# A change to a kernel

A Trainium2 kernel in Tile. Each change is traced through the code before it is run; then its result is given, and at the end why.

## The inputs

From the reference program:

~~~python
D_MODEL = 1024
BATCH = 1
SEQ = 1024
DEPTH = 1
HEAD_DIM = 64
N_ATTN_HEADS = 8
N_KV_GROUPS = 2
HEADS_PER_GROUP = N_ATTN_HEADS // N_KV_GROUPS
ATTN_WIDTH = N_ATTN_HEADS * HEAD_DIM
CONV_WIDTH = D_MODEL - ATTN_WIDTH
KV_WIDTH = N_KV_GROUPS * HEAD_DIM
N_BRANCH = 3
CMP_BLOCK = 32
CMP_STRIDE = 16
CMP_HIDDEN = 4 * HEAD_DIM
SEL_BLOCK = 64
SEL_TOPK = 16
WINDOW = 512
Q_BLOCK = 128
CONV_K = 3
D_FF = 4 * D_MODEL
IN_WIDTH = ATTN_WIDTH + 6 * KV_WIDTH + N_BRANCH * N_ATTN_HEADS + 3 * CONV_WIDTH
EPS = 1e-6
NEG = -1e30
FORCE_BONUS = 1e4
kernel_name = "nsa_shortconv_hymba_trunk"
_drawn_inputs = setup_inputs
def setup_inputs(seed: int = 0) -> dict:
    key = jax.random.key(seed)
    ks = jax.random.split(key, 16)
    f32 = jnp.float32
    def nrm(k, shape, scale):
        return jax.random.normal(k, shape, f32) * scale
    return {
        'x': nrm(ks[0], (BATCH, SEQ, D_MODEL), 1.0),
        'g_mix_norm': 1.0 + nrm(ks[1], (DEPTH, D_MODEL), 0.02),
        'w_in': nrm(ks[2], (DEPTH, D_MODEL, IN_WIDTH), D_MODEL ** -0.5),
        'g_q': 1.0 + nrm(ks[3], (DEPTH, HEAD_DIM), 0.02),
        'g_k': 1.0 + nrm(ks[4], (DEPTH, N_BRANCH, HEAD_DIM), 0.02),
        'pe_cmp': nrm(ks[5], (DEPTH, 2, CMP_BLOCK, HEAD_DIM), 0.1),
        'w_cmp1': nrm(ks[6], (DEPTH, 2, CMP_BLOCK * HEAD_DIM, CMP_HIDDEN), (CMP_BLOCK * HEAD_DIM) ** -0.5),
        'b_cmp1': nrm(ks[7], (DEPTH, 2, CMP_HIDDEN), 0.01),
        'w_cmp2': nrm(ks[8], (DEPTH, 2, CMP_HIDDEN, HEAD_DIM), CMP_HIDDEN ** -0.5),
        'b_cmp2': nrm(ks[9], (DEPTH, 2, HEAD_DIM), 0.01),
        'conv_w': nrm(ks[10], (DEPTH, CONV_K, CONV_WIDTH), CONV_K ** -0.5),
        'g_out': 1.0 + nrm(ks[11], (DEPTH, D_MODEL), 0.02),
        'w_o': nrm(ks[12], (DEPTH, D_MODEL, D_MODEL), (2 * DEPTH * D_MODEL) ** -0.5),
        'g_ffn_norm': 1.0 + nrm(ks[13], (DEPTH, D_MODEL), 0.02),
        'w_up': nrm(ks[14], (DEPTH, D_MODEL, D_FF), D_MODEL ** -0.5),
        'w_down': nrm(ks[15], (DEPTH, D_FF, D_MODEL), (2 * DEPTH * D_FF) ** -0.5),
    }
def setup_inputs(seed=0):
    import zlib
    import numpy as np
    out = dict(_drawn_inputs(seed))
    spreads = {}
    factors = {'g_mix_norm': 2.831,
     'g_q': 8.0,
     'g_k': 8.0,
     'b_cmp1': 8.0,
     'b_cmp2': 8.0,
     'g_out': 4.544,
     'g_ffn_norm': 4.103}
    for name, (base, spread) in spreads.items():
        noise = np.random.default_rng([zlib.crc32(name.encode()), seed]).standard_normal(out[name].shape)
        drawn = base * np.exp(spread * noise) if base else spread * noise
        out[name] = __import__('jax').numpy.asarray(drawn.astype(out[name].dtype))
    for name, factor in factors.items():
        out[name] = (out[name] * factor).astype(out[name].dtype)
    return out
~~~

## The kernel

This version passes the check below. Parts that the changes do not touch are left out, as marked.

~~~python
import heapq
from contextlib import ExitStack
import numpy as np
import concourse.bass as bass
import concourse.tile as tile
from concourse import mybir
from concourse._compat import with_exitstack
F32 = mybir.dt.float32
F32R = mybir.dt.float32r
BF16 = mybir.dt.bfloat16
AF = mybir.ActivationFunctionType
ALU = mybir.AluOpType
AX = mybir.AxisListType
PSUM = bass.MemoryType.PSUM
DRAM = bass.MemoryType.DRAM
P = 128
T = 1024
D = 1024
NT = T // P
KD = D // P
H = 8
G = 2
R = H // G
HD = 64
AW = H * HD
CW = D - AW
# ... lines 27 to 32 left out
QUADS = ((0, 1, 2, 3), (4, 5, 6, 7))
# ... lines 34 to 39 left out
C_KV = AW
C_GATE = AW + 6 * G * HD
C_CONV = C_GATE + 3 * H
# ... lines 43 to 59 left out
    left, right = (side(s) for s in pattern.split("->"))
# ... lines 61 to 77 left out
    def rearrange(self, pattern, **sizes):
        split, order, merged = axes(pattern, self.shadow.shape, sizes)
        s = self.shadow.reshape(split).transpose(order).view()
        s.shape = merged
        return self.step(s, lambda a: a.rearrange(pattern, **sizes))
    def bitcast(self, dt):
        return self.step(self.shadow, lambda a: a.bitcast(dt))
    def unsqueeze(self, k):
        return self.step(np.expand_dims(self.shadow, k), lambda a: a.unsqueeze(k))
    def to_broadcast(self, shape):
        return self.step(np.broadcast_to(self.shadow, shape), lambda a: a.to_broadcast(shape))
# ... lines 89 to 114 left out
        self.base, self.bases, self.raw, self.port, self.plus = None, [], set(), False, 0.0
# ... lines 116 to 123 left out
class Plan:
# ... lines 125 to 144 left out
    def pool(self, **kw):
        outer = self
        class Pool:
            def __enter__(self):
                self.bases, self.real, self.bufs = [], None, kw.get("bufs", 1)
                self.name, self.dram = kw["name"], kw.get("space") == DRAM
                self.psum = kw.get("space") == PSUM
                self.node = outer.pool_node(self.enter)
                return self
            def enter(self):
                self.real_pool = outer.tc.tile_pool(**kw)
                self.real = self.real_pool.__enter__()
            def __exit__(self, *a):
                if outer.done:
                    self.real_pool.__exit__(None, None, None)
                else:
                    n = outer.pool_node(lambda: self.real_pool.__exit__(None, None, None))
                    for b in self.bases:
                        n.preds.update(x.k for x in b.nodes + [b.node])
                    self.bases = None
            def tile(self, shape, dtype, name, tag=None, bufs=None):
                k = dict(name=name)
                if tag is not None:
                    k["tag"] = tag
                if bufs is not None:
                    k["bufs"] = bufs
                b = Base(self, shape, dtype, k)
                ring = outer.rings.setdefault((id(self), tag or name), [bufs or self.bufs])
                b.ring, b.node = ring, outer.node(None, [self.node])
                b.node.base = b
                if len(ring) > 1:
                    b.node.preds.add(ring[-1].node.k)
                ring.append(b)
                outer.bases.append(b)
                self.bases.append(b)
                def make():
                    b.tile = self.real.tile(shape, dtype, **k)
                b.node.do.append(make)
                return View(b, b.shadow, ())
        return Pool()
# ... lines 185 to 190 left out
    def op(self, name, engine, method, a, kw):
        views = [("" if i else "out", v) for i, v in enumerate(a)] + list(kw.items())
        views = [(k, v) for k, v in views if isinstance(v, View)]
        preds, raw, touched = set(), set(), []
# ... lines 195 to 241 left out
    follow = ()
# ... lines 243 to 290 left out
    def schedule(self, weight=lambda n: -.03 * n.k, rings=True):
# ... lines 292 to 341 left out
        while True:
# ... lines 343 to 358 left out
            for e in names:
                if ready[e]:
                    t = free[e]
                elif wait[e]:
# ... lines 363 to 441 left out
def trunk_layer(ctx, tc, x, g_mix_norm, w_in, g_q, g_k, pe_cmp, w_cmp1, b_cmp1, w_cmp2, b_cmp2,
                conv_w, g_out, w_o, g_ffn_norm, w_up, w_down, out):
    plan = Plan(tc)
# ... lines 445 to 449 left out
    conv_w, w_o, w_up, w_down = conv_w[0], w_o[0], w_up[0], w_down[0]
    def pool(stack, name, bufs=1, side=None, space=None):
        kw = {}
        if side is not None:
            kw["side"] = side
        if space is not None:
            kw["space"] = space
        return stack.enter_context(plan.pool(name=name, bufs=bufs, reuse_waits="tile", **kw))
    def tt(eng, o, a, b, op):
        eng.tensor_tensor(o, a, b, op=op)
    def copy_act(o, i, scale=1.0):
        nc.scalar.activation(o, i, AF.Copy, scale=scale)
# ... lines 462 to 464 left out
    def mm3(ps, ah, al, bh, bl, first, last, **kw):
        nc.tensor.matmul(ps, ah, bh, start=first, stop=False, **kw)
        nc.tensor.matmul(ps, ah, bl, start=False, stop=False, **kw)
        nc.tensor.matmul(ps, al, bh, start=False, stop=last, **kw)
    def dup(ap):
        return ap.unsqueeze(1).to_broadcast([P, 2, HD])
    cst = pool(ctx, "cst")
    st = pool(ctx, "st", bufs=3)
    ident = cst.tile([P, P], F32, name="ident")
    nc.gpsimd.memset(ident, 0.0)
    nc.gpsimd.affine_select(out=ident, in_=ident, pattern=[[-1, P]], compare_op=ALU.not_equal, fill=1.0, base=0,
                            channel_multiplier=1)
    mhalf = cst.tile([P, H], F32, name="mhalf")
# ... lines 478 to 481 left out
    nc.scalar.activation(warm, ones, AF.Exp)
    cols = cst.tile([P, 68], F32, name="cols")
    gates = cst.tile([P, NT, G, 3, R], F32, name="gates")
    rconv = cst.tile([P, NT], F32, name="rconv")
    rffn = cst.tile([P, NT], F32, name="rffn")
    qscale = cst.tile([P, H], F32, name="qscale")
    for h in range(H):
        nc.gpsimd.memset(qscale[:, h:h + 1], 0.125 * 2.0 ** (h + 1))
    G_MIX, G_FFN, G_OUT, CONV0, PE0 = 0, 8, 16, 24, 36
    def rsqrt(o, ss, n, scale):
        t = st.tile([P, n], F32, name="rs_t", tag=f"rs{n}")
        nc.vector.tensor_scalar(t, ss, scale, EPS, op0=ALU.mult, op1=ALU.add)
        nc.gpsimd.tensor_tensor(o, t, mhalf[:, :n], op=ALU.pow)
    yacc = {}
    dram = pool(ctx, "dram", space=DRAM)
    kv_d = dram.tile([T, 2 * G * HD], F32, name="kv_d")
# ... lines 498 to 524 stand in the diff
        if alloc is None:
            raw = wp.tile(shape, F32, name="w_raw", bufs=2)
            hi, lo = wp.tile(shape, F32R, name="w_hi"), wp.tile(shape, F32R, name="w_lo")
        else:
            raw, hi, lo = alloc(shape)
        nc.sync.dma_start(raw, src)
        if gcol is None:
            copy_act(hi, raw)
            tt(lo_eng or nc.gpsimd, lo, raw, hi.bitcast(F32), ALU.subtract)
        else:
            for j in range(shape[1]):
                c = cols[:, gcol + j:gcol + j + 1]
                copy_act(hi[:, j], raw[:, j], scale=c)
                nc.vector.scalar_tensor_tensor(lo[:, j], raw[:, j], c, hi[:, j].bitcast(F32),
                                               op0=ALU.mult, op1=ALU.subtract)
        return hi, lo
    wiv = w_in.rearrange("(k p) n -> p k n", p=P)
    def w_chunk(c0, n, lo_eng=None):
        return [w_piece(wiv[:, 2 * j:2 * j + 2, c0:c0 + n], [P, 2, n], gcol=G_MIX + 2 * j)
                for j in range(4)]
    with ExitStack() as a:
        xp = pool(a, "xp", bufs=2, side="right")
        xts = [xp.tile([P, D], F32, name="xt", tag="xt", bufs=8) for _ in range(NT)]
        plan.plus = 100.0
        nc.sync.dma_start(xts[0], x2d[0:P])
        plan.plus = 50.0
# ... lines 551 to 556 left out
        plan.plus = 0.0
        tp = psB.tile([P, 512], F32, name="tp", tag="tr", bufs=3)
        nc.tensor.transpose(tp[:, :68], rows, ident[:68, :68])
        nc.vector.tensor_copy(cols, tp[:, :68])
        def norm_in(tb):
            xt = xts[tb]
            junk = xp.tile([P, D], BF16, name="junk", tag="junk", bufs=1)
            ss = st.tile([P, 1], F32, name="ss")
            nc.scalar.activation(junk, xt, AF.Square, accum_out=ss)
            ri = st.tile([P, 1], F32, name="ri")
            rsqrt(ri, ss, 1, 1.0 / D)
            nc.vector.tensor_scalar(xt, xt, ri, None, op0=ALU.mult)
            for half in range(2):
                tp = psB.tile([P, 4, P], F32, name="tp", tag="tr", bufs=3)
                for j in range(4):
                    k = half * 4 + j
                    nc.tensor.transpose(tp[:, j], xt[:, k * P:(k + 1) * P], ident)
                d = (slice(None), slice(half * 4, half * 4 + 4), slice((tb % 4) * P, (tb % 4 + 1) * P))
                split_psum(hTh[tb // 4][d], hTl[tb // 4][d], tp)
        nc.sync.dma_start(xts[1], x2d[P:2 * P])
        norm_in(0)
        kv_pieces = w_chunk(C_KV, 512)
        for tb in range(2, NT):
            last = nc.sync.dma_start(xts[tb], x2d[tb * P:(tb + 1) * P])
            if tb == 5:
                plan.follow = (last,)
# ... lines 583 to 588 stand in the diff
        pss = [psB.tile([P, 512], F32, name="zp", tag="mm") for _ in tbs]
        for j, (wh, wl) in enumerate(pieces):
            for ps, tb in zip(pss, tbs):
                t = slice((tb % 4) * P, (tb % 4 + 1) * P)
                for i in range(2):
                    k = 2 * j + i
                    mm3(ps[:, :n], hTh[tb // 4][:, k, t], hTl[tb // 4][:, k, t], wh[:, i], wl[:, i],
                        k == 0, k == KD - 1)
# ... lines 597 to 605 stand in the diff
            nc.vector.tensor_reduce(ss, sq.rearrange("p (g d) -> p g d", g=G), axis=AX.X, op=ALU.add)
            ri = st.tile([P, G], F32, name="kri")
            rsqrt(ri, ss, G, 1.0 / HD)
            for g in range(G):
# ... lines 610 to 630 stand in the diff
        plan.follow = ()
        def compress_steps():
            for kv in range(2):
                yield
                ch = cp.tile([P, 16, HD], F32, name="ch")
                for g in range(G):
                    c0 = kv * G * HD + g * HD
                    nc.sync.dma_start(ch[g * 64:(g + 1) * 64],
                                      kv_d[:, c0:c0 + HD].rearrange("(i p) d -> i p d", p=16))
                A = {}
                for half in range(2):
                    A[half] = (cp.tile([P, 8, P], F32R, name=f"ah{half}"), cp.tile([P, 8, P], F32R, name=f"al{half}"))
                for q4 in range(2):
                    yield
                    tp = psB.tile([P, 4, P], F32, name="tp", tag="tr", bufs=3)
                    for j in range(4):
# ... lines 647 to 653 stand in the diff
                        ah, al = A[half]
                        n = P - half
                        d = slice(q4 * 4, q4 * 4 + 4)
                        copy_act(ah[:, d, :n], raw[:, :, half:])
                        tt(nc.gpsimd, al[:, d, :n], raw[:, :, half:], ah[:, d, :n].bitcast(F32), ALU.subtract)
                for half in range(2):
                    if half:
                        for a_ in A[half]:
# ... lines 662 to 677 stand in the diff
                nc.scalar.activation(th, th, AF.Tanh, scale=GELU_C)
                nc.vector.tensor_scalar(hx, hx, 0.5, None, op0=ALU.mult)
                nc.vector.scalar_tensor_tensor(hx, th, 1.0, hx, op0=ALU.add, op1=ALU.mult)
                yield
# ... lines 682 to 699 stand in the diff
                    rsqrt(ri, ss, 1, 1.0 / HD)
                    nc.vector.scalar_tensor_tensor(kcn.rearrange("p (a d) -> p a d", a=2), dup(kc), ri,
                                                   dup(gk_bc[:, 0]), op0=ALU.mult, op1=ALU.mult)
                else:
                    for g in range(G):
                        cps = psB.tile([P, 512], F32, name="cps", tag="mm")
# ... lines 706 to 730 stand in the diff
            nc.scalar.activation(sq, z, AF.Square)
            ss = st.tile([P, H], F32, name="qss")
            nc.vector.tensor_reduce(ss, sq.rearrange("p (h d) -> p h d", h=H), axis=AX.X, op=ALU.add)
            ri = st.tile([P, H], F32, name="qri")
# ... lines 735 to 743 stand in the diff
                copy_act(qg[:, :, g], zg)
                tt(nc.gpsimd, qg[:, :, 1 - g], zg, qg[:, :, g].bitcast(F32), ALU.subtract)
# ... lines 746 to 803 stand in the diff
        KH = [kp.tile([P, KW], F32R, name=f"KH{g}") for g in range(G)]
        KL = kp.tile([P, KW], F32R, name="KL")
        half = [slice(g * HD, (g + 1) * HD) for g in range(G)]
        def split_keys(g, c0, n, ps):
            copy_act(KH[g][:, c0:c0 + n], ps)
            tt(nc.vector, KL[half[g], c0:c0 + n], ps[half[g]], KH[g][half[g], c0:c0 + n].bitcast(F32), ALU.subtract)
        d_sw = kp.tile([P, 1152], F32, name="d_sw")
        d_c = kp.tile([P, 120], F32, name="d_c")
        d_edge = d_sw[:, 512:640]
        for d_, n, step, base in ((d_sw[:, 0:512], 512, 1, -896), (d_sw[:, 512:1152], 640, 1, -512), (d_c, 120, 16, -865)):
            nc.gpsimd.iota(d_, pattern=[[step, n]], base=base, channel_multiplier=-1,
                           allow_small_or_imprecise_dtypes=True)
            nc.gpsimd.affine_select(d_, d_, pattern=[[-step, n]], compare_op=ALU.is_ge, fill=-1e30,
                                    base=-base, channel_multiplier=1)
        nc.gpsimd.affine_select(d_edge, d_edge, pattern=[[1, P]], compare_op=ALU.is_gt, fill=-1e30,
                                base=0, channel_multiplier=-1)
# ... lines 820 to 826 stand in the diff
            split_keys(g, 0, NCMP, tpk[:, 0, g * 64:(g + 1) * 64])
        psB_stack.close()
        cps_stack, psP_stack = ctx.enter_context(ExitStack()), ctx.enter_context(ExitStack())
        psP = pool(psP_stack, "psP", bufs=3, space=PSUM, side="right")
        psC = pool(cps_stack, "psC", space=PSUM, side="right")
        psS_stack = ExitStack()
        psS = pool(psS_stack, "psS", bufs=2, space=PSUM)
        q_load = []
        def scores(tb, g, Qt, filler):
            Qg, Qz = Qt
            W = (tb + 1) * P
            WW = min(W, 640)
            nm = st.tile([P, 3, R], F32, name="nm")
            sm = st.tile([P, 3, R], F32, name="sm")
            pc = pts[g].tile([P, R, NCMP], F32, name="pc", bufs=1)
            Ps = []
            k_w = NCMP + T + W - WW
            N = NCMP + W
            cuts = [N] if N <= 512 else [320, N] if N <= 640 else [N - 512, N] if N <= 1024 else [320, N - 512, N]
            pieces = []
            c0 = 0
            for c1 in cuts:
                parts = [] if c0 else [(0, 0, NCMP, 0)]
                o = max(c0, NCMP)
                parts.append((1, o - NCMP, c1 - o, o - c0))
                pieces.append((c0, c1 - c0, parts))
                c0 = c1
            if WW == 640:
                pieces.append((k_w + 384, 256, [(2, 384, 256, 0)]))
# ... lines 856 to 871 left out
            for sl, r in enumerate(HEADS):
# ... lines 873 to 876 left out
                dst = {0: pc[:, r], 2: pt[:, 0:WW], 1: pt[:, 640:640 + W]}
                seen = set()
                for _, group in banks:
# ... lines 880 to 883 left out
                    for k, m, s0, parts in group:
                        for b, off, n, x in parts:
# ... lines 886 to 889 left out
                            nc.vector.tensor_tensor_reduce(out=dst[b][:, off:off + n], in0=s_[:, s0 + x:s0 + x + n],
                                                           in1=dd[:, d0 + off:d0 + off + n],
                                                           scale=sc, scalar=acc if b in seen else 1e20,
                                                           op0=ALU.add, op1=ALU.min, accum_out=acc)
                            seen.add(b)
                for b in (1, 2):
                    nc.scalar.activation(dst[b], dst[b], AF.Exp, bias=nm[:, b, sl:sl + 1],
                                         scale=-1.0, accum_out=sm[:, b, sl:sl + 1])
# ... lines 898 to 911 left out
            for sl, r in enumerate(HEADS):
                o = dst_w[sl]
                tt(nc.gpsimd, o, o, rr[:, 2, sl:sl + 1].to_broadcast([P, WW]), ALU.mult)
            c = rr[:, 0].rearrange(order, j=2).unsqueeze(3).to_broadcast([P, 2, 2, NCMP])
            tt(nc.gpsimd, pv, pv, c, ALU.mult)
            return (Ps, pc), ra
        def queries(tb):
            Qs = []
            for g in range(G):
                qx = kp.tile([P, R, 2, HD], F32, name="qx", bufs=1)
                q_load.append(nc.sync.dma_start(qx.rearrange("p h a d -> p (h a d)"),
                                                q_d[tb * P:(tb + 1) * P, g * 512:(g + 1) * 512]))
                tp = psP.tile([P, 4, P], F32, name="tpq", tag="pt")
                for r in range(R):
                    nc.tensor.transpose(tp[:, r], qx[:, r].rearrange("p a d -> p (a d)"), ident)
                Qg = kp.tile([P, R, P], F32R, name="Qg", bufs=3)
                Qz = kp.tile([P, R, P], F32R, name="Qz", bufs=2)
                copy_act(Qg, tp)
                nc.gpsimd.memset(Qz[half[1 - g]].bitcast(F32), 0.0)
                nc.gpsimd.tensor_copy(Qz[half[g]], Qg[half[g]])
                Qs.append((Qg, Qz))
            return Qs
        ssc = psS.tile([P, 512], F32, name="s_")[:, :NT]
        plan.plus = -10.0
        for tb in range(NT):
            nc.tensor.matmul(ssc[:, tb:tb + 1], sqs[tb // 4][:, (tb % 4) * P:(tb % 4 + 1) * P], ones,
                             start=True, stop=True)
        plan.plus = 0.0
        rsqrt(rconv, ssc, NT, 1.0 / CW)
# ... lines 941 to 948 stand in the diff
        for it, tb in [*enumerate(ORDER)][6:] + [*enumerate(ORDER)][:6]:
            xt = xq.tile([P, D], F32, name="xt") if it >= 6 else y_tile([P, D], f"y{tb}")
            nc.sync.dma_start(xt, x2d[tb * P:(tb + 1) * P])
            t = slice(tb * P, (tb + 1) * P)
            for nh in range(2):
                n = slice(nh * 512, (nh + 1) * 512)
                tag, bufs = (("ot", 2), ("ot", 2), ("ms", 1))[(it * 2 + nh) % 3]
# ... lines 956 to 962 stand in the diff
                yacc[tb] = xt
            else:
                nc.gpsimd.dma_start(x1_d[tb * P:(tb + 1) * P], xt)
            for i in range(2):
                if kts:
                    k_transposes(*kts.pop(0))
            if it == 3:
                Qn = queries(ORDER[0])
                first = scores(ORDER[0], 0, Qn[0], [])
    b_stack.close()
    e1 = pool(ctx, "e1", side="right")
    with ExitStack() as c_:
        wo_p = pool(c_, "wo_p", bufs=4, side="right")
        pp_ = pool(c_, "pp_", bufs=2, side="right")
        c2 = c_.enter_context(ExitStack())
        pq = pool(c2, "pq", bufs=2, side="right")
        pts.append(pool(c2, "pt1", side="right"))
        wo_pc = []
        VC.append(pq.tile([P, G, P], F32R, name="vco", bufs=1))
        nc.gpsimd.memset(VC[1][:64].bitcast(F32), 0.0)
        copy_act(VC[1][64:], VC[0][:64].bitcast(F32))
        def load_wo():
            for c in range(4):
                wo_pc.append(w_piece(wov[:, c:c + 1], [P, 1, D], gcol=G_OUT + c,
                                     alloc=lambda sh: (e1.tile(sh, F32, name="w_raw", tag="x"), wo_p.tile(sh, F32R, name="w_hi"), wo_p.tile(sh, F32R, name="w_lo"))))
        def weigh(tb, g, probs, rr, osb):
            Ps, pc = probs
            nw = min(tb + 1, 5)
            steps = []
            og = osb[:, g * 256:(g + 1) * 256].rearrange("p (i j d) -> p j i d", i=2, j=2)
            def load(ins):
                n = len(ins)
                tp = psP.tile([P, 4, P], F32, name="tp", tag="pt")[:, :n]
# ... lines 996 to 1023 left out
            def drain(n):
                while len(fifo) > n:
                    ot, first, last, hl, v = fifo.pop(0)
# ... lines 1027 to 1029 left out
            def block(ot, first, last, ins, v):
                hl = load(ins)
# ... lines 1032 to 1041 left out
            steps.append(lambda: drain(0))
# ... lines 1043 to 1045 left out
        def finish(tb, osb):
# ... lines 1047 to 1049 left out
            ri = st.tile([P, 1], F32, name="ri")
            rsqrt(ri, ss, 1, 1.0 / AW)
            tp = psC.tile([P, 4, P], F32, name="tpo", tag="ms", bufs=1)
# ... lines 1053 to 1057 left out
            for nh in range(2):
# ... lines 1059 to 1061 left out
                for c in range(4):
                    wh, wl = wo_pc[c]
# ... lines 1064 to 1082 left out
        for it, tb in enumerate(order):
# ... lines 1084 to 1117 left out
            hop[name] = [pl_.tile([P, 4, 512], F32R, name=f"{name}{q}") for q in "hl"]
        def turn(name, tb, row):
            tp = bank_e("tp").rearrange("p (a b) -> p a b", a=4)
# ... lines 1121 to 1141 left out
        def up_raw(q):
            raw = (ex.tile([P, KD, 2 * P], F32, name="wu", tag="x") if q % 3 == 0 else
                   vp.tile([P, KD, 2 * P], F32, name="wu", tag=("vs", "vw")[q % 3 - 1]))
# ... lines 1145 to 1150 left out
        def split(pair, raw, eng):
            hi, lo = pair
# ... lines 1153 to 1157 left out
        UP = {"A11": ("B11", "X"), "A12": ("B21", "W"), "S2": ("T2", "X"), "S1": ("T1", "Z"), "S3": ("T3", "X"),
# ... lines 1159 to 1161 left out
        def product(A, ps, name):
            wh, wl = [k4(a) for a in w_unit()]
            split((wh, wl), A[name], LO[name])
            b, chain = UP[name]
# ... lines 1166 to 1168 left out
            bh, bl = hop[b]
            for k in range(4):
                mm3(ps[chain], wh[:, k], wl[:, k], bh[:, k], bl[:, k], start and k == 0, k == 3,
                    skip_group_check=True)
# ... lines 1173 to 1187 left out
        for tb in late[:-1]:
            differences(tb)
        for tb in late[:-1]:
# ... lines 1191 to 1206 left out
        for tb in late[:-1]:
            turn("B22", tb, rows[tb][1])
            turn("T4", tb, rows[mate(tb)][1])
        tb = late[-1]
# ... lines 1211 to 1296 left out
    def down_raw(q):
        raw = (vp.tile([P, 2, D], F32, name="wd", tag=("vs", "vw")[q % 2]) if q % 4 < 2 else
# ... lines 1299 to 1320 left out
        X = [None] * 4
# ... lines 1322 to 1355 left out
def kernel(**inputs):
# ... lines 1357 to 1363 left out
    for name in _INS:
        a = _np.ascontiguousarray(inputs[name])
        arrays[f"in_{name}_dram"] = a
        args.append(nc.dram_tensor(f"in_{name}_dram", a.shape, _mybir.dt.from_np(a.dtype), kind="ExternalInput").ap())
    for i, (shape, dtype) in enumerate(_OUTS):
        dt = _mybir.dt.from_np(_np.dtype(dtype))
        args.append(nc.dram_tensor(f"out_{i}_dram", shape, dt, kind="ExternalOutput").ap())
# ... lines 1371 to 1375 left out
~~~

## The check

Each version is built for the chip and then run in the instruction-level simulator with its race detector on. The run must end, and the outputs must be finite and agree with the reference within bounds. A version can fail by a data race, a semaphore race, a deadlock, NaN or inf, wrong values, a read of memory that it has not written, or a refusal by the build. The simulator fills memory that was never written with NaN and refuses most reads of bytes that still belong to an earlier tile. Tile gives a tile its slot at its first write; tiles of one tag take their slots in the order in which the code first writes them, while other ready work may be reordered; a deadlock over slots is found when the kernel is built. The race detector takes semaphore waits and drains, with what follows from them, as order. Queue order serves between TensorE's matmuls and transposes, except in the row-tile case below; on another engine it does not order a compute instruction's write after an earlier compute instruction's read, whatever the distance. It also counts as data races, when nothing orders them, two engines on one PSUM bank and 32-partition quadrant, reads included; two matmuls from different row tiles of one tiling mode into one bank and quadrant; and two Pool instructions in which different Q7 cores both read or both write the same 16 partitions, the cores being counted from each operand's start partition. A wait on an engine's compute instruction covers its earlier compute instructions. Most reads of SBUF or PSUM bytes last written under another tensor's name are refused, padding included.

## Change 1, to the kernel above

~~~diff
--- before.py
+++ after.py
@@ -498,27 +498,23 @@
     q_d = dram.tile([T, 2 * AW], F32, name="q_d")
     x1_d = dram.tile([T, D], F32, name="x1_d")
     x2_d = dram.tile([T, D], F32, name="x2_d")
+    k_d = [dram.tile([T, G * 2 * HD], F32, name=f"k_d{br}") for br in range(2)]
+    v_d = {br: dram.tile([T, G * 2 * HD], F32, name=f"v_d{br}") for br in "sw"}
     u_d = [dram.tile([7, P, 512], F32, name=f"u_d{q}") for q in range(NPAIR)]
-    yp = pool(ctx, "yp")
-    vp = pool(ctx, "vp")
-    def y_tile(shape, name):
-        return yp.tile(shape, F32, name=name, tag="y", bufs=6)
-    V = {br: vp.tile([P, NT, G, 2, HD], F32R, name=f"v{br}", tag=f"v{br}") for br in ("s", "w")}
-    VC = [vp.tile([P, G, P], F32R, name="vc")]
+    lp = pool(ctx, "lp")
+    VC = [lp.tile([P, G, P], F32R, name="vc")]
     nc.gpsimd.memset(VC[0][64:].bitcast(F32), 0.0)
-    us = [y_tile([P, T + 2], f"u{i}") for i in range(2)]
-    kn = [y_tile([P, 2, 2, G, 2 * HD], f"kn{i}") for i in range(4)]
-    tl_stack = ExitStack()
-    tlp = pool(tl_stack, "tlp")
-    kcn = tlp.tile([P, 2 * HD], F32, name="kcn")
-    gq_bc = tlp.tile([P, HD], F32, name="gq_bc")
-    gk_bc = tlp.tile([P, 3, HD], F32, name="gk_bc")
     ht_stack = ExitStack()
     htp = pool(ht_stack, "htp")
     hTh = [htp.tile([P, KD, 512], F32R, name=f"hTh{i}") for i in range(2)]
     hTl = [htp.tile([P, KD, 512], F32R, name=f"hTl{i}") for i in range(2)]
-    b_stack = ExitStack()
-    wp = pool(b_stack, "wp", bufs=6, side="right")
+    b_stack, wp_stack = ExitStack(), ExitStack()
+    twp = pool(b_stack, "twp", side="right")
+    kcn = twp.tile([P, 2 * HD], F32, name="kcn")
+    gq_bc = twp.tile([P, HD], F32, name="gq_bc")
+    gk_bc = twp.tile([P, 3, HD], F32, name="gk_bc")
+    TD = {n: [twp.tile([P, 4, 512], F32R, name=f"{n}{q}") for q in "hl"] for n in ("t1", "t2")}
+    wp = pool(wp_stack, "wp", bufs=4, side="right")
     psB_stack = ExitStack()
     psB = pool(psB_stack, "psB", bufs=5, space=PSUM)
     def w_piece(src, shape, gcol=None, alloc=None, lo_eng=None):
@@ -583,6 +579,8 @@
                 nc.gpsimd.dma_start(gq_bc, g_q.partition_broadcast(P))
                 nc.gpsimd.dma_start(gk_bc, g_k.partition_broadcast(P))
                 plan.follow = ()
+                tt(nc.vector, gk_bc, gk_bc, gq_bc.unsqueeze(1).to_broadcast([P, 3, HD]), ALU.mult)
+                plan.follow = ()
         for tb in range(1, NT):
             norm_in(tb)
     def z_tokens(pieces, tbs, n, steps=iter(()), per=0):
@@ -597,9 +595,47 @@
             for _ in range(per):
                 next(steps, None)
         return list(zip(tbs, pss))
+    tdp = pool(ht_stack, "tdp")
+    TD["t4"] = [tdp.tile([P, 4, 512], F32R, name=f"t4{q}") for q in "hl"]
+    def quarter(i, j):
+        return [a[j][:, 4 * i:4 * i + 4] for a in (hTh, hTl)]
+    TD["b11"], TD["b12"], TD["b21"], TD["b22"] = quarter(0, 0), quarter(0, 1), quarter(1, 0), quarter(1, 1)
+    def split_sum(o, k, raw):
+        hi, lo = [a[:, k] for a in TD[o]]
+        copy_act(hi, raw)
+        tt(nc.vector, lo, raw, hi.bitcast(F32), ALU.subtract)
+    def token_sums(tp_):
+        f = {n: [a.bitcast(F32) for a in TD[n]] for n in TD}
+        for k in range(4):
+            (b11h, b11l), (b12h, b12l), (b21h, b21l), (b22h, b22l) = \
+                [[a[:, k] for a in f[n]] for n in ("b11", "b12", "b21", "b22")]
+            a, b = [tp_.tile([P, 512], F32, name=n, bufs=2) for n in ("ta", "tb")]
+            tt(nc.vector, a, b12h, b11h, ALU.subtract)
+            tt(nc.vector, b, b12l, b11l, ALU.subtract)
+            tt(nc.vector, a, a, b, ALU.add)
+            split_sum("t1", k, a)
+            tt(nc.vector, b, b22h, a, ALU.subtract)
+            tt(nc.vector, b, b, b22l, ALU.add)
+            split_sum("t2", k, b)
+            a = tp_.tile([P, 512], F32, name="ta", bufs=2)
+            tt(nc.vector, a, b21h, b, ALU.subtract)
+            tt(nc.vector, a, a, b21l, ALU.add)
+            split_sum("t4", k, a)
+    def third_sum(tp_):
+        f = {n: [a.bitcast(F32) for a in TD[n]] for n in ("b12", "b22")}
+        for k in range(4):
+            (ah, al), (bh, bl) = [[a[:, k] for a in f[n]] for n in ("b12", "b22")]
+            a, b = [tp_.tile([P, 512], F32, name=n, bufs=1) for n in ("ta", "tb")]
+            tt(nc.vector, a, bh, ah, ALU.subtract)
+            tt(nc.vector, b, bl, al, ALU.subtract)
+            tt(nc.vector, a, a, b, ALU.add)
+            split_sum("b12", k, a)
+    sums_stack = ExitStack()
+    token_sums(pool(sums_stack, "tsp"))
     with ExitStack() as b1:
         zt = pool(b1, "zt", bufs=2, side="right")
-        def k_norm(src, br, dst):
+        def k_norm(src, br, tb):
+            dst = zt.tile([P, G, 2 * HD], F32, name="krow")
             sq = zt.tile([P, G * HD], F32, name="ksq")
             nc.scalar.activation(sq, src, AF.Square)
             ss = st.tile([P, G], F32, name="kss")
@@ -610,21 +646,24 @@
                 nc.vector.scalar_tensor_tensor(dst[:, g].rearrange("p (a d) -> p a d", a=2),
                                                dup(src[:, g * HD:(g + 1) * HD]),
                                                ri[:, g:g + 1], dup(gk_bc[:, br]), op0=ALU.mult, op1=ALU.mult)
+            nc.sync.dma_start(k_d[br - 1][tb * P:(tb + 1) * P], dst.rearrange("p g d -> p (g d)"))
         def v_split(src, br, tb):
-            v = V[br][:, tb]
+            v = zt.tile([P, G, 2, HD], F32R, name="vrow")
             s = src.rearrange("p (g d) -> p g d", g=G)
             copy_act(v[:, :, 0], s)
             tt(nc.gpsimd, v[:, :, 1], s, v[:, :, 0].bitcast(F32), ALU.subtract)
+            nc.sync.dma_start(v_d[br][tb * P:(tb + 1) * P], v.rearrange("p g a d -> p (g a d)").bitcast(F32))
         for tb, ps in (a for tbs in ((0, 1), (2, 3), (4, 5, 6, 7)) for a in z_tokens(kv_pieces, tbs, 512)):
             z = zt.tile([P, 512], F32, name="z")
             copy_act(z, ps)
             nc.scalar.dma_start(kv_d[tb * P:(tb + 1) * P], z[:, 0:256])
-            k_norm(z[:, 256:384], 1, kn[tb // 2][:, tb % 2, 0])
+            k_norm(z[:, 256:384], 1, tb)
             v_split(z[:, 384:512], "s", tb)
+        sums_stack.close()
         cs = b1.enter_context(ExitStack())
         cp = pool(cs, "cp", side="right")
         b1_bc = cp.tile([P, 2, 256], F32, name="b1_bc")
-        b2_bc = tlp.tile([P, 2, HD], F32, name="b2_bc")
+        b2_bc = cp.tile([P, 2, HD], F32, name="b2_bc")
         plan.follow = (last,)
         nc.gpsimd.dma_start(b1_bc, b_cmp1.partition_broadcast(P))
         nc.gpsimd.dma_start(b2_bc, b_cmp2.partition_broadcast(P))
@@ -647,7 +686,7 @@
                         pp = q4 * 4 + j
                         nc.tensor.transpose(tp[:, j], ch[:, 2 * pp:2 * pp + 2], ident)
                     for half in range(2):
-                        raw = zt.tile([P, 4, P], F32, name="araw")
+                        raw = cp.tile([P, 4, P], F32, name="araw", bufs=1)
                         c0 = PE0 + kv * 16 + half * 8 + q4 * 4
                         pe = cols[:, c0:c0 + 4].unsqueeze(2).to_broadcast([P, 4, P])
                         tt(nc.vector, raw, tp, pe, ALU.add)
@@ -662,16 +701,18 @@
                             nc.gpsimd.memset(a_[:, :, P - 1:P].bitcast(F32), 0.0)
                 w1v = w_cmp1[kv].rearrange("(k p) n -> p k n", p=P)
                 hp = psB.tile([P, 512], F32, name="hp", tag="mm")
-                for j in range(4):
+                for j in range(8):
                     yield
-                    wh, wl = w_piece(w1v[:, 4 * j:4 * j + 4], [P, 4, 256], lo_eng=nc.vector)
-                    for i in range(4):
-                        k = 4 * j + i
+                    wh, wl = w_piece(w1v[:, 2 * j:2 * j + 2], [P, 2, 256], lo_eng=nc.vector,
+                                     alloc=lambda sh: [wp.tile(sh, F32, name="w_raw", bufs=2)] +
+                                     [cp.tile(sh, F32R, name="w1" + n, tag="w1", bufs=3) for n in "hl"])
+                    for i in range(2):
+                        k = 2 * j + i
                         ah, al = A[k // 8]
                         mm3(hp[:, :256], ah[:, k % 8], al[:, k % 8], wh[:, i], wl[:, i], k == 0, k == 15)
-                hx = tlp.tile([P, 256], F32, name="hx")
+                hx = cp.tile([P, 256], F32, name="hx")
                 tt(nc.vector, hx, hp[:, :256], b1_bc[:, kv], ALU.add)
-                th = tlp.tile([P, 256], F32, name="th", tag="th")
+                th = cp.tile([P, 256], F32, name="th", tag="th")
                 tt(nc.vector, th, hx, hx, ALU.mult)
                 nc.vector.tensor_scalar(th, th, 0.044715, 1.0, op0=ALU.mult, op1=ALU.add)
                 tt(nc.vector, th, th, hx, ALU.mult)
@@ -682,18 +723,18 @@
                 tp = psB.tile([P, 4, P], F32, name="tp", tag="tr", bufs=3)
                 for j in range(2):
                     nc.tensor.transpose(tp[:, j], hx[:, j * P:(j + 1) * P], ident)
-                hT = tlp.tile([P, 2, P], F32, name="hT", tag="th")
+                hT = cp.tile([P, 2, P], F32, name="hT", tag="th")
                 nc.vector.tensor_copy(hT, tp[:, 0:2])
-                w2 = tlp.tile([P, 2, HD], F32, name="w2")
+                w2 = cp.tile([P, 2, HD], F32, name="w2")
                 nc.sync.dma_start(w2, w_cmp2[kv].rearrange("(j p) d -> p j d", p=P))
                 yield
                 if kv == 0:
                     cps = psB.tile([P, 512], F32, name="cps", tag="mm")
                     for j in range(2):
                         nc.tensor.matmul(cps[:, :HD], hT[:, j], w2[:, j], start=j == 0, stop=j == 1)
-                    kc = tlp.tile([P, HD], F32, name="kc")
+                    kc = cp.tile([P, HD], F32, name="kc")
                     tt(nc.vector, kc, cps[:, :HD], b2_bc[:, 0], ALU.add)
-                    sq = tlp.tile([P, HD], F32, name="kcsq")
+                    sq = cp.tile([P, HD], F32, name="kcsq")
                     ss = st.tile([P, 1], F32, name="ss")
                     nc.scalar.activation(sq, kc, AF.Square, accum_out=ss)
                     ri = st.tile([P, 1], F32, name="ri")
@@ -706,25 +747,13 @@
                         for j in range(2):
                             nc.tensor.matmul(cps[:64, :HD], hT[:, j, g * 64:(g + 1) * 64], w2[:, j],
                                              start=j == 0, stop=j == 1)
-                        vc = tlp.tile([64, HD], F32, name="vcr")
+                        vc = cp.tile([64, HD], F32, name="vcr")
                         tt(nc.vector, vc, cps[:64, :HD], b2_bc[:64, 1], ALU.add)
                         copy_act(VC[0][:64, g, 0:HD], vc)
                         tt(nc.vector, VC[0][:64, g, HD:], vc, VC[0][:64, g, 0:HD].bitcast(F32), ALU.subtract)
         steps = compress_steps()
-        pieces = w_chunk(C_KV + 512, 280)
-        for tb, ps in (a for tbs in QUADS for a in z_tokens(pieces, tbs, 280, steps, 1)):
-            z = zt.tile([P, 512], F32, name="z")
-            copy_act(z[:, :280], ps[:, :280])
-            k_norm(z[:, 0:128], 2, kn[tb // 2][:, tb % 2, 1])
-            v_split(z[:, 128:256], "w", tb)
-            e = st.tile([P, 3 * H], F32, name="ge")
-            nc.scalar.activation(e, z[:, 256:280], AF.Exp, scale=-1.0)
-            for g in range(G):
-                eg = e[:, g * 12:(g + 1) * 12].rearrange("p (i j b) -> p b j i", i=2, b=3)
-                nc.vector.tensor_scalar(gates[:, tb, g].rearrange("p b (j i) -> p b j i", j=2), eg, 1.0, 1e20,
-                                        op0=ALU.add, op1=ALU.min)
         pieces = w_chunk(0, 512, lo_eng=nc.vector)
-        for tb, ps in (a for tbs in QUADS for a in z_tokens(pieces, tbs, 512, steps, 1)):
+        for tb, ps in (a for tbs in (QUADS[1], (0,), (1,), (2,), (3,)) for a in z_tokens(pieces, tbs, 512, steps, 1)):
             z = zt.tile([P, 512], F32, name="z")
             copy_act(z, ps)
             sq = zt.tile([P, 512], F32, name="qsq", bufs=1)
@@ -735,9 +764,8 @@
             rsqrt(ri, ss, H, 1.0 / HD)
             tt(nc.vector, ri, ri, qscale, ALU.mult)
             qn = zt.tile([P, H, 2, HD], F32R, name="qn", bufs=1)
-            for h in range(H):
-                c = slice(h * HD, (h + 1) * HD)
-                nc.vector.scalar_tensor_tensor(z[:, c], z[:, c], ri[:, h:h + 1], gq_bc, op0=ALU.mult, op1=ALU.mult)
+            zh = z.rearrange("p (h d) -> p h d", h=H)
+            tt(nc.vector, zh, zh, ri.unsqueeze(2).to_broadcast([P, H, HD]), ALU.mult)
             for g in range(G):
                 zg = z[:, g * 256:(g + 1) * 256].rearrange("p (r d) -> p r d", r=R)
                 qg = qn[:, g * R:(g + 1) * R]
@@ -746,58 +774,171 @@
             nc.sync.dma_start(q_d[tb * P:(tb + 1) * P], qn.rearrange("p h a d -> p (h a d)").bitcast(F32))
         for _ in steps:
             pass
+        cs.close()
+        wc_stack = ExitStack()
+        wc = pool(wc_stack, "wc")
+        pieces = w_chunk(C_KV + 512, 280)
+        for tb, ps in (a for tbs in (QUADS[1], (0, 1), (2,), (3,)) for a in z_tokens(pieces, tbs, 280)):
+            z = zt.tile([P, 512], F32, name="z")
+            copy_act(z[:, :280], ps[:, :280])
+            k_norm(z[:, 0:128], 2, tb)
+            v_split(z[:, 128:256], "w", tb)
+            e = st.tile([P, 3 * H], F32, name="ge")
+            nc.scalar.activation(e, z[:, 256:280], AF.Exp, scale=-1.0)
+            for g in range(G):
+                eg = e[:, g * 12:(g + 1) * 12].rearrange("p (i j b) -> p b j i", i=2, b=3)
+                nc.vector.tensor_scalar(gates[:, tb, g].rearrange("p b (j i) -> p b j i", j=2), eg, 1.0, 1e20,
+                                        op0=ALU.add, op1=ALU.min)
+    wp_stack.close()
+    third_sum(wc)
     with ExitStack() as b2:
         mcp = pool(b2, "mcp", side="right")
         MCh = mcp.tile([P, 4, T], F32R, name="MCh")
         MCl = mcp.tile([P, 4, T], F32R, name="MCl")
         b2z = b2.enter_context(ExitStack())
-        cz = pool(b2z, "cz", bufs=2, side="right")
-        def z_chan(piece, th):
-            wh, wl = piece
-            ps = psB.tile([P, 512], F32, name="zc", tag="mm")
-            for k in range(KD):
-                mm3(ps, wh[:, k], wl[:, k], hTh[th][:, k], hTl[th][:, k], k == 0, k == KD - 1)
-            return ps
-        sqs = [cz.tile([P, 512], F32, name=f"sqs{th}", bufs=1) for th in range(2)]
-        for c in range(4):
-            def cpiece(which):
-                c0 = C_CONV + which * CW + c * P
-                return w_piece(wiv[:, :, c0:c0 + P], [P, KD, P], gcol=G_MIX)
-            u = us[c % 2]
+        cz = pool(b2z, "cz", side="right")
+        sqs = [cz.tile([P, 512], F32, name=f"sqs{th}") for th in range(2)]
+        def us_tile(name):
+            return cz.tile([P, T + 2], F32, name=name, tag="u", bufs=3)
+        def half_tile(name):
+            return cz.tile([P, 512], F32, name=name, tag="ct", bufs=3)
+        def channels(c0, c1):
+            A = {}
+            for j in range(2):
+                raw = wc.tile([P, 4, 2, P], F32, name="wcr", bufs=4)
+                ks = slice(4 * j, 4 * j + 4)
+                if c1 == c0 + P:
+                    nc.sync.dma_start(raw.rearrange("p k i n -> p k (i n)"), wiv[:, ks, c0:c0 + 2 * P])
+                else:
+                    for i, c in enumerate((c0, c1)):
+                        nc.sync.dma_start(raw[:, :, i], wiv[:, ks, c:c + P])
+                for k in range(4):
+                    copy_act(raw[:, k], raw[:, k], scale=cols[:, G_MIX + 4 * j + k:G_MIX + 4 * j + k + 1])
+                A[f"A1{j + 1}"], A[f"A2{j + 1}"] = raw[:, :, 0], raw[:, :, 1]
+            PART = {"A11": ("b11", "X"), "S1": ("t1", "Z"), "S2": ("t2", "X"), "A12": ("b21", "W"),
+                    "S3": ("b12", "X"), "S4": ("b22", "Z"), "A22": ("t4", "X")}
+            ps = {}
+            for name, (b, chain) in PART.items():
+                hi, lo = [wc.tile([P, 4, P], F32R, name=f"wcu{q}", bufs=3) for q in "hl"]
+                copy_act(hi, A[name])
+                tt(nc.vector, lo, A[name], hi.bitcast(F32), ALU.subtract)
+                if name == "A11":
+                    tt(nc.vector, A["A11"], A["A11"], A["A21"], ALU.subtract)
+                    tt(nc.vector, A["A21"], A["A21"], A["A22"], ALU.add)
+                    A["S3"], A["S1"] = A["A11"], A["A21"]
+                    A["S2"] = wc.tile([P, 4, P], F32, name="wcs", bufs=1)
+                    tt(nc.vector, A["S2"], A["A22"], A["S3"], ALU.subtract)
+                if name == "A12":
+                    tt(nc.vector, A["A12"], A["A12"], A["S2"], ALU.subtract)
+                    A["S4"] = A["A12"]
+                if chain not in ps:
+                    ps[chain] = psB.tile([P, 512], F32, name="z" + chain, tag="mm")
+                bh, bl = TD[b]
+                for k in range(4):
+                    mm3(ps[chain], hi[:, k], lo[:, k], bh[:, k], bl[:, k], k == 0 and name in ("A11", "A12", "S1"),
+                        k == 3, skip_group_check=True)
+                yield name, ps[chain]
+        def u_pair(c):
+            u = us_tile("u")
+            u0, u1 = u[:, 2:514], u[:, 514:1026]
             nc.vector.memset(u[:, 0:2], 0.0)
-            piece = cpiece(0)
-            for th in range(2):
-                ps = z_chan(piece, th)
-                copy_act(u[:, 2 + th * 512:2 + (th + 1) * 512], ps)
-            piece = cpiece(1)
-            for th in range(2):
-                ps = z_chan(piece, th)
-                a = u[:, 2 + th * 512:2 + (th + 1) * 512]
-                tt(nc.vector, a, ps, a, ALU.mult)
-            piece = cpiece(2)
-            next(steps, None)
+            for name, ps in channels(C_CONV + c * P, C_CONV + CW + c * P):
+                if name == "A11":
+                    copy_act(u0, ps)
+                elif name == "A12":
+                    tt(nc.vector, u0, ps, u0, ALU.add)
+                elif name == "S2":
+                    copy_act(u1, ps)
+                elif name == "S1":
+                    a = half_tile("ca")
+                    copy_act(a, ps)
+                elif name == "S3":
+                    tt(nc.vector, a, ps, a, ALU.add)
+                elif name == "S4":
+                    tt(nc.vector, u1, ps, u1, ALU.add)
+                    tt(nc.gpsimd, u1, u1, a, ALU.mult)
+                else:
+                    tt(nc.vector, u0, ps, u0, ALU.mult)
+            v = us_tile("cv")
             cw = [cols[:, CONV0 + j * 4 + c:CONV0 + j * 4 + c + 1] for j in range(3)]
             for th in range(2):
                 o = th * 512
-                v = cz.tile([P, 512], F32, name="cv", bufs=1)
-                nc.vector.tensor_scalar(v, u[:, o:o + 512], cw[0], None, op0=ALU.mult)
+                vh = v[:, o:o + 512]
+                nc.vector.tensor_scalar(vh, u[:, o:o + 512], cw[0], None, op0=ALU.mult)
                 for j in (1, 2):
-                    nc.vector.scalar_tensor_tensor(v, u[:, o + j:o + j + 512], cw[j], v,
-                                                   op0=ALU.mult, op1=ALU.add)
-                ps = z_chan(piece, th)
-                tt(nc.vector, v, ps, v, ALU.mult)
-                copy_act(MCh[:, c, o:o + 512], v)
-                tt(nc.gpsimd, MCl[:, c, o:o + 512], v, MCh[:, c, o:o + 512].bitcast(F32), ALU.subtract)
-                ceng = nc.vector if c == 3 else nc.gpsimd
-                if c == 0:
-                    tt(nc.gpsimd, sqs[th], v, v, ALU.mult)
+                    nc.vector.scalar_tensor_tensor(vh, u[:, o + j:o + j + 512], cw[j], vh, op0=ALU.mult, op1=ALU.add)
+            return v
+        def conv_out(c, th, vh):
+            t = slice(th * 512, (th + 1) * 512)
+            copy_act(MCh[:, c, t], vh)
+            tt(nc.gpsimd, MCl[:, c, t], vh, MCh[:, c, t].bitcast(F32), ALU.subtract)
+            ceng = nc.vector if c >= 2 else nc.gpsimd
+            if c == 0:
+                tt(nc.gpsimd, sqs[th], vh, vh, ALU.mult)
+            else:
+                tt(ceng, vh, vh, vh, ALU.mult)
+                tt(ceng, sqs[th], sqs[th], vh, ALU.add)
+        wov = w_o.rearrange("(k p) n -> p k n", p=P)
+        wo_raw = []
+        for c in (0, 2):
+            vs = [u_pair(c + i) for i in range(2)]
+            v = [[a[:, th * 512:(th + 1) * 512] for th in range(2)] for a in vs]
+            for name, ps in channels(C_CONV + 2 * CW + c * P, C_CONV + 2 * CW + (c + 1) * P):
+                if name == "A11":
+                    t0 = half_tile("c0")
+                    copy_act(t0, ps)
+                    for i in range(2 * c):
+                        raw = us_tile("wor")[:, :D] if i == 2 else wc.tile([P, D], F32, name="wor", tag="wcr", bufs=4)
+                        nc.sync.dma_start(raw, wov[:, 4 + i])
+                        wo_raw.append(raw)
+                elif name == "A12":
+                    tt(nc.vector, t0, ps, t0, ALU.add)
+                    tt(nc.gpsimd, v[0][0], v[0][0], t0, ALU.mult)
+                    conv_out(c, 0, v[0][0])
+                elif name == "S2":
+                    t1 = half_tile("c1")
+                    copy_act(t1, ps)
+                elif name == "S1":
+                    a = half_tile("ca")
+                    copy_act(a, ps)
+                elif name == "S3":
+                    tt(nc.vector, a, ps, a, ALU.add)
+                    tt(nc.gpsimd, v[1][1], v[1][1], a, ALU.mult)
+                    conv_out(c + 1, 1, v[1][1])
+                elif name == "S4":
+                    tt(nc.vector, t1, ps, t1, ALU.add)
+                    tt(nc.gpsimd, v[0][1], v[0][1], t1, ALU.mult)
+                    conv_out(c, 1, v[0][1])
                 else:
-                    tt(ceng, v, v, v, ALU.mult)
-                    tt(ceng, sqs[th], sqs[th], v, ALU.add)
+                    tt(nc.vector, v[1][0], ps, v[1][0], ALU.mult)
+                    conv_out(c + 1, 0, v[1][0])
+        pieces = []
+        for c in range(4):
+            hi, lo = [a[:, 2 * (c % 2):2 * (c % 2) + 2] for a in TD[("t2", "t1")[c // 2]]]
+            g = cols[:, G_OUT + 4 + c:G_OUT + 5 + c]
+            r = wo_raw[c].rearrange("p (j n) -> p j n", j=2)
+            for j in range(2):
+                copy_act(hi[:, j], r[:, j], scale=g)
+                nc.vector.scalar_tensor_tensor(lo[:, j], r[:, j], g, hi[:, j].bitcast(F32), op0=ALU.mult, op1=ALU.subtract)
+            pieces.append((hi, lo))
         tpk = psB.tile([P, 4, P], F32, name="tpk", tag="tr", bufs=3)
         nc.tensor.transpose(tpk[:, 0], kcn, ident)
+        wc_stack.close()
         ht_stack.close()
-        tl_stack.close()
+        yp = pool(ctx, "yp")
+        vp = pool(ctx, "vp")
+        def y_tile(shape, name):
+            return yp.tile(shape, F32, name=name, tag="y", bufs=6)
+        V = {br: vp.tile([P, NT, G, 2, HD], F32R, name=f"v{br}", tag=f"v{br}") for br in "sw"}
+        kn = {}
+        for br in range(2):
+            for qd in range(2):
+                kn[br, qd] = y_tile([P, 4, G, 2 * HD], f"kn{br}{qd}")
+                nc.sync.dma_start(kn[br, qd].rearrange("p t g d -> p t (g d)"),
+                                  k_d[br][qd * 512:(qd + 1) * 512].rearrange("(t p) n -> p t n", p=P))
+        for br in "sw":
+            nc.sync.dma_start(V[br].rearrange("p t g a d -> p t (g a d)").bitcast(F32),
+                              v_d[br].rearrange("(t p) n -> p t n", p=P))
         kp_stack = ExitStack()
         kp = pool(kp_stack, "kp")
         KW = NCMP + 2 * T
@@ -820,7 +961,7 @@
         def k_transposes(g, br, qd):
             tp = psP.tile([P, 4, P], F32, name="tp", tag="pt")
             for j in range(4):
-                nc.tensor.transpose(tp[:, j], kn[qd * 2 + j // 2][:, j % 2, br, g], ident)
+                nc.tensor.transpose(tp[:, j], kn[br, qd][:, j, g], ident)
             c0 = NCMP + br * T + qd * 512
             split_keys(g, c0, 512, tp.rearrange("p a b -> p (a b)"))
         for g in range(G):
@@ -941,8 +1082,6 @@
         b2z.close()
         pts = [pool(kp_stack, "pt0")]
         xq = pool(b2, "xq", bufs=1, side="right")
-        wov = w_o.rearrange("(k p) n -> p k n", p=P)
-        pieces = [w_piece(wov[:, 4 + c:5 + c], [P, 1, D], gcol=G_OUT + 4 + c) for c in range(4)]
         kts = [(i % 2, i // 2 % 2, i // 4) for i in range(8)]
         for i in range(4):
             k_transposes(*kts.pop(0))
@@ -956,7 +1095,7 @@
                 ps = psC.tile([P, 512], F32, name="wc", tag=tag, bufs=bufs)
                 for c in range(4):
                     wh, wl = pieces[c]
-                    mm3(ps, MCh[:, c, t], MCl[:, c, t], wh[:, 0, n], wl[:, 0, n], c == 0, c == 3)
+                    mm3(ps, MCh[:, c, t], MCl[:, c, t], wh[:, nh], wl[:, nh], c == 0, c == 3)
                 nc.vector.scalar_tensor_tensor(xt[:, n], ps, rconv[:, tb:tb + 1], xt[:, n],
                                                op0=ALU.mult, op1=ALU.add)
             if it < 6:
~~~

### Trace

**1. Hunks, in order.**
- Allocation: new DRAM tiles k_d and v_d; `lp` holds VC; `twp` (right) holds kcn, gq_bc, gk_bc, t1, t2; `wp` drops to 4 bufs; yp and vp move later.
- gk_bc is multiplied by gq_bc.
- `tdp` holds t4; `token_sums` and `third_sum` form sums of quarters of hTh/hTl.
- k_norm and v_split store rows to DRAM.
- The compression temporaries move to `cp`; w1 comes in 8 pieces, tag w1, 3 bufs.
- The q loop runs before the `C_KV + 512` loop, with new token groups; gq leaves the q scaling.
- The conv branch becomes `channels`, `u_pair`, `conv_out`, with tags wcr(4), wcu(3), u(3), ct(3) and PSUM tag mm.
- w_o pieces go into t1 and t2; kn and V are reloaded from DRAM; `k_transposes` and the `mm3` call take new indices.

**2. Space.** Are the conv-phase pools too large?
- Left: hTh/hTl 65536, t4 16384, lp 1024, wc 16384+12288+2048+4096 = 34816. Sum 117760.
- Right: twp 512+256+768+32768 = 34304, mcp 32768, cz 4096 + 3*4128 + 6144 = 22624. Sum 89696.
- Together 207456 bytes. The Trainium skill's SBUF page gives about 208 KiB usable, leaving about 5,400 bytes for `cst` and `st`. Printed cst tiles take about 1700, and st holds small vectors three deep. A few of their lines are left out, so the margin is narrow but looks positive.
- The compression phase: 82944 left, then 34304, wp 8192+32768 = 40960, zt 15360, and cp near 34500. That gives about 208100, again under the limit.

**3. Pool nesting.** Left order is lp, ht, tdp, then tsp, closed before wc opens; wc closes before ht. On the right, twp, wp, zt, cp close in reverse, and mcp opens above twp after `wp_stack.close()`. w_o pieces live in twp, which lasts until `b_stack.close()`. This is stack-like.

**4. Algebra of the seven products.** `token_sums`: t1 = b12-b11, t2 = b22-t1, t4 = b21-t2. `third_sum`: b12 becomes b22-b12, after the last z_tokens read of hTh[1].
- After A11's split, A11 becomes A11-A21 (S3), A21 becomes A21+A22 (S1), S2 = A22-S3 = A21+A22-A11. After A12's split, S4 = A12-S2.
- X runs P(A11), +P(S2), +P(S3), +P(A22). Z runs P(S1), +P(S4). W is P(A12).
- In `u_pair`, u0 = P(A11)+W is C11; u1 = X after S2, plus Z after S4, is C12; a = P(S1) plus X after S3 is C22; final X is C21. The products u0*C21 and u1*C22 pair the same tokens. The values are right.

**5. PSUM accumulation.** Start is true at k == 0 only for A11, A12 and S1, one per bank. The PSUM page states that the `first_mm` matmul clears bits and later ones accumulate where they are set; engine reads leave the bits alone. X, Z and W occupy separate mm banks. Mid-chain reads by ACT and DVE depend on tile tracking, and the next write to X follows that tracked read.

**6. Slot rings.** wcr: in the c = 2 output pass, two weight tiles are live when wor 0, 1 and 3 are requested. Two take slots of `u_pair(3)`'s dead tiles; the third waits for raw j=0, last read by the S3 split. S3 needs no later DMA, so no cycle. Tag u: order u, cv, u, cv, u, cv, u, cv, wor; never more than three live, since the previous u is dead once its cv is formed. Tag ct: c0, ca, c1 are exactly three.

**7. Output pass, c = 0, by hand.** PART's dict order is A11, S1, S2, A12, S3, S4, A22.
- A11: t0 = X. S1: a = Z. S2: t1 = X.
- A12: `conv_out(c, 0, v[0][0])` is conv_out(0, 0). Its `c == 0` arm runs `tt(nc.gpsimd, sqs[th], vh, vh, ALU.mult)`, so sqs[0] is first written here.
- S3: `conv_out(c + 1, 1, v[1][1])` is conv_out(1, 1). Inside, c is 1, so the else arm runs: `tt(ceng, vh, vh, vh, ALU.mult)`, then `tt(ceng, sqs[th], sqs[th], vh, ALU.add)` with th = 1.
- S4: conv_out(0, 1) runs `tt(nc.gpsimd, sqs[1], vh, vh, ALU.mult)`.
- A22: conv_out(1, 0) adds into sqs[0], already written.

**8. Does anything write sqs[1] before S3?** sqs comes from `cz.tile([P, 512], F32, name=f"sqs{th}")`, with no memset. In the old loop, c = 0 finished both halves before c = 1. In the new code c = 0 is the first pass of `for c in (0, 2)`, and `u_pair` never touches sqs. The first operation on sqs[1] is therefore the read-modify-write at S3. Tracing order also fixes the dependency: the S4 write follows the S3 read and write, so scheduling cannot put initialisation first. The bytes come from right-side space that zt, cp or wp held, or are unwritten; both are refused reads. Had it continued, S4 would overwrite sqs[1], losing channel block 1 of tokens 512 to 1023 and leaving rconv finite but wrong.

**9. Remaining places.** For the c = 2 pass, sqs[1] is already written. k_d rows hold 256 floats and the load `(t p) n -> p t n` with qd*512 matches `kn[br, qd][:, j, g]`. V's 256 columns per token match v_d. In the w_o pieces, hi[:, j] covers columns j*512 and is read as `wh[:, nh]`, consistent. gk_bc[:, 0..2] carries gq into every key branch, so every q·k product keeps both factors.

**10. Weighing.** The uninitialised read of sqs[1] is certain on every schedule and occurs before rconv is formed. The narrow space margin is only a possible earlier refusal. The forecast is a refused read of unwritten or stale bytes; wrong rconv values would be the later consequence.

Verdict before the run: it reads memory that it has not written, or goes out of bounds (chance of passing: 3 in 100).

### Result

The version read memory that it had not written, or went out of bounds.

~~~text
RuntimeError: Attempt to read data for sbuf tensor sqs1_2070 (id: 418) accessed memory that's potentially conflicting with
  - w_lo_1473 (line 181, id: 324)
~~~

## Trying a fix

Steps 7 and 8 found this fault. The refused tensor, `sqs1_2070`, is `sqs[1]`; the conflicting `w_lo_1473` is an earlier tile whose bytes it covers. A repair must make `conv_out(1, 1)` the initialising call and `conv_out(0, 1)` an adding one.

~~~diff
--- before.py
+++ after.py
@@ -874,5 +874,5 @@
             tt(nc.gpsimd, MCl[:, c, t], vh, MCh[:, c, t].bitcast(F32), ALU.subtract)
             ceng = nc.vector if c >= 2 else nc.gpsimd
-            if c == 0:
+            if c == th:
                 tt(nc.gpsimd, sqs[th], vh, vh, ALU.mult)
             else:
~~~

The calls come as (0, 0), (1, 1), (0, 1), (1, 0), so `c == th` picks the first call on each half, and the other six of the eight add. No tile or byte is added, and the in-place square in `conv_out(0, 1)` follows its split reads and is the last use of that half. What remains is a fault hidden behind the refusal, such as a race or a bound missed in the seven-product sums; a pass is more likely. Chance of passing: 76 in 100.

The patched version passed the check.

The pass confirms the cure: `sqs[0]` and `sqs[1]` each start with a product, and the check found no fault hidden behind the refusal, though the patched version was not run on a chip. It moves the in-place square from `conv_out(1, 1)` to `conv_out(0, 1)` and gives up no part of the change. The forecast calls the in-place square in `conv_out(0, 1)` "the last use of that half"; the add into `sqs[th]` on the next line reads it once more. That the square follows its split reads rests on `op` in `Plan`, most of whose lines are left out; the pass agrees with it. The "must" before the patch is too strong: setting both halves of `sqs` to zero before the first pass and always adding would also be a repair.

## Why change 1 failed

The deciding rule is the check's: most reads of bytes last written under another tensor's name are refused, and the add into `sqs[1]` is such a read. The earlier kernel was protected by its loop, which finished both halves of c = 0 before c = 1, so `c == 0` always named the first access. On a chip (not run), S4 would overwrite sqs[1] and lose channel block 1 for tokens 512 to 1023, leaving rconv wrong there.

The trace in hindsight. The forecast before the run was right. Steps 7 and 8 decided it, and they hold. The message settles what step 8 left open as "zt, cp or wp held, or are unwritten": the bytes had belonged to a w_lo tile. Recounting gives 117760 + 89696 = 207456 bytes, about 5,400 below the limit of about 212,800, and 208128 for the compression phase. Step 2's margin depended on left-out cst and st lines; the build got through to simulation, so space was no obstacle. Step 8's account of a lost contribution is sound but was not run. The patched version adds every block into sqs, so rconv gets all of them.

To carry over. When a loop that accumulates is reordered or split into partial products, list the calls in their new order for each accumulator half and check that the initialising write, chosen here by `c == 0`, is still the first access to that half.
